# A change to a kernel

A Trainium2 kernel in Tile for eight cores. Each change is traced through the code before it is run; then its result is given, and at the end why.

## The inputs

From the reference program:

~~~python
D_MODEL = 1024
BATCH = 1
SEQ = 512
DEPTH = 1
N_ATTN_HEADS = 8
SUB_HEAD_DIM = 64
V_HEAD_DIM = 2 * SUB_HEAD_DIM
ATTN_WIDTH = N_ATTN_HEADS * V_HEAD_DIM
ROPE_THETA = 10000.0
Q_BLOCK = 128
LAMBDA_BASE = 0.8
LAMBDA_AMP = 0.6
LAMBDA_RATE = 0.3
LRU_WIDTH = 1024
LRU_BLOCKS = 8
LRU_BLOCK_DIM = LRU_WIDTH // LRU_BLOCKS
CONV_WIDTH = 4
CONV_PAD_LEFT = (CONV_WIDTH - 1) // 2
CONV_PAD_RIGHT = CONV_WIDTH - 1 - CONV_PAD_LEFT
LRU_C = 8.0
N_DIRECTIONS = 2
N_GATED_BRANCHES = 2
PROJ_WIDTH = 3 * ATTN_WIDTH + 2 * LRU_WIDTH + N_GATED_BRANCHES * D_MODEL
SPLIT_POINTS = (ATTN_WIDTH, 2 * ATTN_WIDTH, 3 * ATTN_WIDTH,
                3 * ATTN_WIDTH + LRU_WIDTH, 3 * ATTN_WIDTH + 2 * LRU_WIDTH)
N_GROUPS = 4
EXPERTS_PER_GROUP = 4
N_EXPERTS = N_GROUPS * EXPERTS_PER_GROUP
TOP_K_IN_GROUP = 2
EXPERT_HIDDEN = 512
TOKEN_BLOCK = 128
RMS_EPS = 1e-6
kernel_name = "hybrid_diffattn_rglru_hmoe_encoder"
~~~

The reference program's inputs, by name, type and shape, before any split over the cores:

~~~text
x: bfloat16 [1, 512, 1024]
norm1_gain: bfloat16 [1, 1024]
w_in: bfloat16 [1, 1024, 7168]
b_gates: bfloat16 [1, 2048]
q_norm_gain: bfloat16 [1, 64]
k_norm_gain: bfloat16 [1, 64]
lambda_q1: bfloat16 [1, 64]
lambda_k1: bfloat16 [1, 64]
lambda_q2: bfloat16 [1, 64]
lambda_k2: bfloat16 [1, 64]
attn_subln_gain: bfloat16 [1, 128]
w_attn_o: bfloat16 [1, 1024, 1024]
conv_w: bfloat16 [1, 4, 1024]
conv_b: bfloat16 [1, 1024]
lru_wa: bfloat16 [1, 2, 8, 128, 128]
lru_ba: bfloat16 [1, 2, 1024]
lru_wi: bfloat16 [1, 2, 8, 128, 128]
lru_bi: bfloat16 [1, 2, 1024]
lru_lambda: bfloat16 [1, 2, 1024]
w_lru_o: bfloat16 [1, 1024, 1024]
w_out: bfloat16 [1, 1024, 1024]
norm2_gain: bfloat16 [1, 1024]
w_group_router: bfloat16 [1, 1024, 4]
b_group_router: bfloat16 [1, 4]
w_expert_router: bfloat16 [1, 1024, 16]
b_expert_router: bfloat16 [1, 16]
w_expert_gate: bfloat16 [1, 16, 1024, 512]
w_expert_up: bfloat16 [1, 16, 1024, 512]
w_expert_down: bfloat16 [1, 16, 512, 1024]
~~~

## The kernel

This version passes the check below.

~~~python
import math
import numpy as np
import concourse.bass as bass
from concourse import mybir
F32 = mybir.dt.float32
F16 = mybir.dt.float16
BF = mybir.dt.bfloat16
I32 = mybir.dt.int32
ACT = mybir.ActivationFunctionType
ALU = mybir.AluOpType
AX = mybir.AxisListType
CORES = ("core_a", "core_b", "hbm")
GROUPS = [list(range(8))]
EPS = 1e-6
S = 512
C = 192
NS = 4 * C
HS = NS // 2
NT = NS // 128
D = 1024
def input_shard_spec():
    return {
        "lru_wa": (None, None, CORES, None, None),
        "lru_wi": (None, None, CORES, None, None),
        "lru_ba": (None, None, CORES),
        "lru_bi": (None, None, CORES),
        "lru_lambda": (None, None, CORES),
        "conv_w": (None, None, CORES),
        "conv_b": (None, CORES),
        "w_expert_gate": (None, None, None, ("core_b", "hbm")),
        "w_expert_up": (None, None, None, ("core_b", "hbm")),
        "w_expert_down": (None, None, ("core_b", "hbm"), None),
    }
def _tables():
    pos = np.arange(S, dtype=np.float32)
    inv = (10000.0 ** (-np.arange(0, 64, 2, dtype=np.float32) / 64)).astype(np.float32)
    ang = pos[:, None] * inv[None, :]
    cs = np.stack([np.cos(ang), np.sin(ang)]).astype(np.float32)
    return np.ascontiguousarray(cs.reshape(2, 4, 128, 32).transpose(2, 0, 1, 3))
def kernel(tc, ins, outs):
    nc = tc.nc
    V, A, P, T = nc.vector, nc.scalar, nc.gpsimd, nc.tensor
    out = outs[0]
    from contextlib import ExitStack
    with ExitStack() as st:
        sb = st.enter_context(tc.sbuf_pool(name="sb", bufs=1))
        psum = ExitStack()
        pp = psum.enter_context(tc.psum_pool(name="pp", bufs=8))
        front = ExitStack()
        fp = front.enter_context(tc.sbuf_pool(name="fp", bufs=1))
        wk = front.enter_context(tc.sbuf_pool(name="wk", bufs=2))
        def ps(dt=F32):
            return pp.tile([128, 512 if dt == F32 else 1024], dt, tag="ps", name="ps")
        pid = nc.sync.partition_id()
        vr1 = fp.tile([8, 128], BF, name="vr1")
        nc.scalar.dma_start(out=vr1[:], in_=ins["norm1_gain"][0].rearrange("(a b) -> a b", b=128))
        x_sb = fp.tile([128, 4, D], BF, tag="A8", name="x_sb")
        xin = ins["x"][0].rearrange("(t p) d -> p t d", p=128)
        for t in range(4):
            nc.sync.dma_start(out=x_sb[:, t, :], in_=xin[:, t, :])
        w_in = ins["w_in"][0]
        wq = fp.tile([128, 8, 8, 128], BF, tag="W", name="wq")
        def load_w(j):
            nc.sync.dma_start(
                out=wq[:, :, j, :],
                in_=w_in[:, bass.ds(pid * 128 + j * 1024, 128)].rearrange("(k p) n -> p k n", p=128),
            )
        id32 = sb.tile([128, 128], F32, name="id32")
        P.memset(id32[:], 0.0)
        P.affine_select(out=id32[:], in_=id32[:], compare_op=ALU.not_equal, fill=1.0, base=0, pattern=[[-1, 128]], channel_multiplier=1)
        idb = sb.tile([128, 128], BF, name="idb")
        P.memset(idb[:], 0.0)
        P.affine_select(out=idb[:], in_=idb[:], compare_op=ALU.not_equal, fill=1.0, base=0, pattern=[[-1, 128]], channel_multiplier=1)
        vr = fp.tile([16, 128], BF, name="vr")
        V.memset(vr[:], 0.0)
        pidg = nc.gpsimd.partition_id()
        lam_in = fp.tile([128, 6, 64], BF, name="lam_in")
        for i, n in enumerate(("q_norm_gain", "k_norm_gain")):
            nc.gpsimd.dma_start(out=lam_in[:, 4 + i, :], in_=ins[n][0].partition_broadcast(128))
        nc.gpsimd.dma_start(out=vr[0:4, :], in_=ins["conv_w"][0])
        nc.gpsimd.dma_start(out=vr[4:5, :], in_=ins["conv_b"][:, :])
        nc.gpsimd.dma_start(out=vr[5:7, :], in_=ins["lru_ba"][0])
        nc.gpsimd.dma_start(out=vr[7:9, :], in_=ins["lru_bi"][0])
        nc.gpsimd.dma_start(out=vr[9:11, :], in_=ins["lru_lambda"][0])
        bg = ins["b_gates"][0].rearrange("(a c) -> a c", a=2)
        nc.gpsimd.dma_start(out=vr[11:13, :], in_=bg[:, bass.ds(pidg * 128, 128)])
        nc.gpsimd.dma_start(out=vr[13:14, :], in_=ins["attn_subln_gain"][:, :])
        load_w(0)
        load_w(1)
        load_w(2)
        tabs = fp.tile([128, 2, 4, 32], F32, name="tabs")
        nc.sync.dma_start(out=tabs[:], in_=nc.inline_tensor(_tables(), name="ropetab")[:])
        load_w(3)
        lw = fp.tile([128, 2, 2, 128], BF, name="lw")
        nc.sync.dma_start(out=lw[:, 0], in_=ins["lru_wa"][0, :, 0].rearrange("d i o -> i d o"))
        nc.sync.dma_start(out=lw[:, 1], in_=ins["lru_wi"][0, :, 0].rearrange("d i o -> i d o"))
        load_w(4)
        load_w(5)
        load_w(6)
        for i, n in enumerate(("lambda_q1", "lambda_k1", "lambda_q2", "lambda_k2")):
            nc.sync.dma_start(out=lam_in[:, i, :], in_=ins[n][0].partition_broadcast(128))
        br = sb.tile([64, 20], BF, name="br")
        nc.sync.dma_start(out=br[:, 0:4], in_=ins["b_group_router"][0].partition_broadcast(64))
        nc.sync.dma_start(out=br[:, 4:20], in_=ins["b_expert_router"][0].partition_broadcast(64))
        x_own = sb.tile([64, D], BF, name="x_own")
        nc.sync.dma_start(out=x_own[:], in_=ins["x"][0, bass.ds(pid * 64, 64), :])
        n2g = sb.tile([128, 8], BF, name="n2g")
        nc.sync.dma_start(out=n2g[:], in_=ins["norm2_gain"][0].rearrange("(p k) -> p k", k=8))
        wr = sb.tile([128, 8, 20], BF, name="wr")
        nc.sync.dma_start(out=wr[:, :, 0:4], in_=ins["w_group_router"][0].rearrange("(p k) n -> p k n", k=8))
        nc.sync.dma_start(out=wr[:, :, 4:20], in_=ins["w_expert_router"][0].rearrange("(p k) n -> p k n", k=8))
        w_ao = sb.tile([128, 8, D], BF, name="w_ao")
        w_lo = sb.tile([128, 8, D], BF, name="w_lo")
        w_ou = sb.tile([128, 8, 8, 128], BF, name="w_ou")
        for w_sb, n in ((w_lo, "w_lru_o"), (w_ao, "w_attn_o")):
            src = ins[n][0].rearrange("(k p) n -> p k n", p=128)
            for h in range(2):
                nc.sync.dma_start(out=w_sb[:, 4 * h : 4 * h + 4], in_=src[:, 4 * h : 4 * h + 4])
        wg = sb.tile([128, 8, 8, 128], BF, name="wg")
        wu = sb.tile([128, 8, 8, 128], BF, name="wu")
        half = pid // 4
        def load_e(w_sb, n, h):
            src = ins[n][0].rearrange("(i a) (p k) n -> a p i k n", a=2, k=8)
            nc.sync.dma_start(out=w_sb[:, 2 * h : 2 * h + 2], in_=src[bass.ds(half, 1), :, 2 * h : 2 * h + 2].squeeze(0))
        for h in range(4):
            load_e(wg, "w_expert_gate", h)
        nc.scalar.preload_act_table_set("natural_log_exp_and_others")
        id16 = sb.tile([128, 128], F16, name="id16")
        V.tensor_copy(id16[:], id32[:])
        ones = sb.tile([128, 128], F32, name="ones")
        V.memset(ones[:], 1.0)
        eps_t = sb.tile([128, 1], F32, name="eps_t")
        V.memset(eps_t[:], EPS)
        tiny = sb.tile([128, 1], F32, name="tiny")
        V.memset(tiny[:], 1e-36)
        def rsqrt(dst, a, scale):
            pr = a.shape[0]
            A.activation(dst, a, ACT.Ln, bias=eps_t[:pr], scale=scale)
            return A.activation(dst, dst, ACT.Exp, scale=-0.5)
        def newton(y, a, scale):
            pr, n = a.shape
            g = wk.tile([128, 4], F32, tag="nwg", name="nwg")[:pr, :n]
            t = wk.tile([128, 4], F32, tag="nwt", name="nwt")[:pr, :n]
            V.tensor_scalar(g, a, -0.5 * scale, -0.5 * EPS, ALU.mult, ALU.add)
            V.tensor_tensor(t, y, y, ALU.mult)
            V.tensor_tensor(t, t, g, ALU.mult)
            V.scalar_tensor_tensor(y, t, 1.5, y, ALU.add, ALU.mult)
        ss = fp.tile([128, 4], F32, name="ss")
        xh = fp.tile([128, 8, S], F16, name="xh")
        xl = fp.tile([128, 8, S], F16, tag="B8", name="xl")
        def sumsq(t):
            junk = wk.tile([128, D], BF, tag="f", bufs=4, name="junk")
            A.activation(junk[:], x_sb[:, t, :], ACT.Square, accum_out=ss[:, t : t + 1])
        with tc.manual_schedule(engines={mybir.EngineType.Activation, mybir.EngineType.DVE, mybir.EngineType.PE}):
            pv = ps(BF)
            T.transpose(pv[:, 0:8], vr1[:], idb[0:8, 0:8])
            vg = fp.tile([128, 8], F32, name="vg")
            A.copy(vg[:], pv[:, 0:8])
            sumsq(0)
            sumsq(1)
            for k in range(8):
                p = ps(BF)
                for t in range(4):
                    T.transpose(p[:, t * 128 : t * 128 + 128], x_sb[:, t, k * 128 : k * 128 + 128], idb[:])
                A.activation(xh[:, k, :], p[:, 0:512], ACT.Copy, scale=vg[:, k : k + 1])
                V.scalar_tensor_tensor(xl[:, k, :], p[:, 0:512], vg[:, k : k + 1], xh[:, k, :], ALU.mult, ALU.subtract)
            sumsq(2)
            sumsq(3)
            rx = fp.tile([128, 4], F32, name="rx")
            rsqrt(rx[:], ss[:], 1.0 / D)
            newton(rx[:], ss[:], 1.0 / D)
        def proj_qk(t):
            p = ps()
            for k in range(8):
                for h, src in enumerate((xh, xl)):
                    T.matmul(p[:, 0:256], lhsT=src[:, k, t * 128 : t * 128 + 128], rhs=wq[:, k, 0:2, :].rearrange("p a b -> p (a b)"), start=(k == 0 and h == 0), stop=(k == 7 and h == 1))
            return p
        def proj_T(j):
            p = ps()
            for k in range(8):
                T.matmul(p[:], lhsT=wq[:, k, j, :], rhs=xh[:, k, :], start=(k == 0), stop=(k == 7))
            return p
        dg = fp.tile([128, 4, 128], F32, tag="dg", name="dg")
        for t in range(4):
            V.tensor_scalar(dg[:, t, :], id32[:], rx[:, t : t + 1], None, ALU.mult)
        ta = fp.tile([128, 4, 2, 2, 32], F32, name="ta")
        tb = fp.tile([128, 4, 2, 2, 32], F32, name="tb")
        gq = fp.tile([128, 2, 2, 32], F32, name="gq")
        P.tensor_scalar(gq[:, 0], lam_in[:, 4, :].rearrange("p (a b) -> p a b", a=2), 0.125, None, ALU.mult)
        P.tensor_copy(gq[:, 1], lam_in[:, 5, :].rearrange("p (a b) -> p a b", a=2))
        gqn = fp.tile([128, 2, 32], F32, name="gqn")
        P.tensor_scalar(gqn[:], gq[:, :, 1, :], -1.0, None, ALU.mult)
        for i in range(2):
            for h in range(2):
                P.tensor_tensor(ta[:, :, i, h, :], tabs[:, 0], gq[:, i, h, :].unsqueeze(1).to_broadcast([128, 4, 32]), ALU.mult)
                g = gq[:, i, 0, :] if h else gqn[:, i, :]
                P.tensor_tensor(tb[:, :, i, h, :], tabs[:, 1], g.unsqueeze(1).to_broadcast([128, 4, 32]), ALU.mult)
        vh = fp.tile([128, 4, 128], F16, name="vh")
        vl = fp.tile([128, 4, 128], F16, name="vl")
        ms = fp.tile([128, 4, 4], F32, name="ms")
        q0 = fp.tile([128, 4, 4, 64], F32, name="q0")
        QS = fp.tile([128, 4, 6, 128], F16, name="QS")
        fr = fp.tile([128, 4, 4], F32, name="fr")
        def norm(t, p):
            A.activation(q0[:, t].rearrange("p a b -> p (a b)"), p[:, 0:256], ACT.Copy, scale=rx[:, t : t + 1])
            sq = wk.tile([128, 4, 64], F32, name="sq")
            A.activation(sq[:].rearrange("p a b -> p (a b)"), p[:, 0:256], ACT.Square, scale=rx[:, t : t + 1])
            V.tensor_reduce(ms[:, t, :], sq[:], AX.X, ALU.add)
            return rsqrt(fr[:, t], ms[:, t, :], 1.0 / 64)
        def rope(t):
            newton(fr[:, t], ms[:, t, :], 1.0 / 64)
            qt = q0[:, t]
            V.tensor_tensor(qt, qt, fr[:, t].unsqueeze(2).to_broadcast([128, 4, 64]), ALU.mult)
            qv = qt.rearrange("p (i c) d -> p i c d", i=2)
            m1 = wk.tile([128, 2, 2, 64], F32, name="m1")
            m2 = wk.tile([128, 2, 2, 64], F32, name="m2")
            for h in range(2):
                for i in range(2):
                    P.tensor_tensor(m2[:, i, :, 32 * h : 32 * h + 32], qv[:, i, :, 32 - 32 * h : 64 - 32 * h], tb[:, t, i, h, :].unsqueeze(1).to_broadcast([128, 2, 32]), ALU.mult)
            V.tensor_tensor(m1[:], qv, ta[:, t].rearrange("p i a b -> p i (a b)").unsqueeze(2).to_broadcast([128, 2, 2, 64]), ALU.mult)
            V.tensor_tensor(m1[:], m1[:], m2[:], ALU.add)
            A.copy(QS[:, t, 0:2, 0:64], m1[:, 0])
            for c in range(2):
                P.tensor_copy(QS[:, t, 2 + c, :].rearrange("p (a b) -> p a b", a=2), m1[:, 1, c, :].unsqueeze(1).to_broadcast([128, 2, 64]))
            V.tensor_tensor(QS[:, t, 0:2, 64:128], m1[:, 0], QS[:, t, 0:2, 0:64], ALU.subtract)
            V.tensor_tensor(QS[:, t, 4:6, 0:64], m1[:, 1], QS[:, t, 2:4, 0:64], ALU.subtract)
            P.tensor_copy(QS[:, t, 4:6, 64:128], QS[:, t, 4:6, 0:64])
        logs = [norm(t, proj_qk(t)) for t in range(4)]
        pv2 = ps(BF)
        T.transpose(pv2[:, 0:16], vr[:], idb[0:16, 0:16])
        vc = fp.tile([128, 16], F32, name="vc")
        V.tensor_copy(vc[:], pv2[:, 0:16])
        cd = fp.tile([128, 4, 128], BF, name="cd")
        for j in range(4):
            P.tensor_scalar(cd[:, j, :], idb[:], vc[:, j : j + 1], None, ALU.mult)
        sp = fp.tile([128, 2], F32, name="sp")
        nl = fp.tile([128, 2], F32, name="nl")
        V.tensor_scalar(nl[:], vc[:, 9:11], -1.0, None, ALU.mult)
        al = fp.tile([128, 2], F32, name="al")
        V.tensor_tensor(al[:], nl[:], vc[:, 9:11], ALU.min)
        A.activation(sp[:], al[:], ACT.Exp)
        logs.append(A.activation(sp[:], sp[:], ACT.Ln, bias=1.0))
        pR = ps()
        T.matmul(pR[:], lhsT=ones[:], rhs=dg[:].rearrange("p a b -> p (a b)"), start=True, stop=True)
        with ExitStack() as after:
            for i in logs:
                after.enter_context(tc.issue_after(i.ins))
            pret = tc.keep_in_program_order(A.preload_act_table(ACT.Tanh))
        early = ExitStack()
        early.enter_context(tc.issue_after(pret.ins))
        R = fp.tile([128, S], F32, name="R")
        A.copy(R[:], pR[:])
        rope(0)
        lx = fp.tile([128, S + 3], F16, name="lx")
        V.memset(lx[:, 0:1], 0.0)
        V.memset(lx[:, S + 1 : S + 3], 0.0)
        pl = proj_T(3)
        V.tensor_tensor(lx[:, 1 : S + 1], pl[:], R[:], ALU.mult)
        V.scalar_tensor_tensor(sp[:], nl[:], 0.0, sp[:], ALU.max, ALU.add)
        sp4 = fp.tile([128, 2], F32, name="sp4")
        V.tensor_scalar(sp4[:], sp[:], 4.0, None, ALU.mult)
        sp4n = fp.tile([128, 2], F32, name="sp4n")
        V.tensor_scalar(sp4n[:], sp[:], -4.0, None, ALU.mult)
        hb = fp.tile([128, 8], F32, name="hb")
        V.tensor_scalar(hb[:, 0:8], vc[:, 5:13], 0.5, None, ALU.mult)
        pgate = [proj_T(5)]
        pvv = ps()
        def project_v(t):
            for k in range(8):
                for h, src in enumerate((xh, xl)):
                    T.matmul(pvv[:, t * 128 : t * 128 + 128], lhsT=src[:, k, t * 128 : t * 128 + 128], rhs=wq[:, k, 2, :], start=(k == 0 and h == 0), stop=(k == 7 and h == 1))
        project_v(0)
        project_v(1)
        pc = ps()
        for j in range(4):
            T.matmul(pc[:], lhsT=cd[:, j, :], rhs=lx[:, j : j + S], start=(j == 0), stop=(j == 3))
        xr = fp.tile([128, S], F16, name="xr")
        A.activation(xr[:], pc[:], ACT.Identity, bias=vc[:, 4:5])
        project_v(2)
        rope(1)
        rope(2)
        rope(3)
        lp = fp.tile([128, 2, 64], F32, name="lp")
        lamp = lam_in[:, 0:4, :].rearrange("p (a b) d -> p a b d", b=2)
        V.tensor_tensor(lp[:], lamp[:, :, 0, :], lamp[:, :, 1, :], ALU.mult)
        ls = fp.tile([128, 2], F32, name="ls")
        V.tensor_reduce(ls[:], lp[:], AX.X, ALU.add)
        le = fp.tile([128, 2], F32, name="le")
        A.activation(le[:], ls[:], ACT.Exp)
        lam_init = 0.8 - 0.6 * math.exp(-0.3 * 0)
        nlam = fp.tile([128, 1], F32, name="nlam")
        V.scalar_tensor_tensor(nlam[:], le[:, 1:2], -lam_init, le[:, 0:1], ALU.add, ALU.subtract)
        sg = fp.tile([128, 1], F32, name="sg")
        V.tensor_scalar(sg[:], vc[:, 13:14], 1.0 - lam_init, None, ALU.mult)
        LA = fp.tile([128, 4, S], F32, tag="A8", name="LA")
        LZ = fp.tile([128, 2, S], F32, name="LZ")
        ga = fp.tile([128, 8, 2, 64], F32, name="ga")
        def gate(i):
            gt = wk.tile([128, S], F32, tag="f", bufs=4, name="gt")
            V.tensor_tensor(gt[:], pgate[i][:], R[:], ALU.mult)
            ins_ = A.activation(gt[:], gt[:], ACT.Tanh, bias=hb[:, 6 + i : 7 + i], scale=0.5)
            P.tensor_scalar(ga[:, :, i, :], gt[:].rearrange("p (s f) -> p s f", s=8), 0.5, 0.5, ALU.mult, ALU.add)
            return ins_
        def recur(d):
            pa = ps()
            T.matmul(pa[:], lhsT=lw[:, 0, d, :], rhs=xr[:], start=True, stop=True)
            pi = ps()
            T.matmul(pi[:], lhsT=lw[:, 1, d, :], rhs=xr[:], start=True, stop=True)
            tha = wk.tile([128, S], F32, tag="f", bufs=4, name="tha")
            A.activation(tha[:], pa[:], ACT.Tanh, bias=hb[:, d : d + 1], scale=0.5)
            thi = wk.tile([128, S], F32, tag="f", bufs=4, name="thi")
            A.activation(thi[:], pi[:], ACT.Tanh, bias=hb[:, 2 + d : 3 + d], scale=0.5)
            A.activation(LA[:, d], tha[:], ACT.Exp, bias=sp4n[:, d : d + 1], scale=sp4n[:, d : d + 1])
            A.activation(LZ[:, d], tha[:], ACT.Tanh, bias=sp4[:, d : d + 1], scale=sp4[:, d : d + 1])
            a2 = wk.tile([128, S], F32, tag="f", bufs=4, name="a2")
            P.tensor_tensor(a2[:], LA[:, d], LA[:, d], ALU.mult)
            V.scalar_tensor_tensor(LA[:, 2 + d], thi[:], 1.0, xr[:], ALU.add, ALU.mult)
            V.scalar_tensor_tensor(LZ[:, d], a2[:], 1.0, LZ[:, d], ALU.add, ALU.mult)
        recur(0)
        gate(0)
        pg = proj_T(4)
        gg = fp.tile([128, S], F32, tag="dg", name="gg")
        V.tensor_tensor(gg[:], pg[:], R[:], ALU.mult)
        g2 = wk.tile([128, S], F32, tag="f", bufs=4, name="g2")
        P.tensor_tensor(g2[:], gg[:], gg[:], ALU.mult)
        recur(1)
        V.scalar_tensor_tensor(g2[:], g2[:], 1.0 / 0.044715, gg[:], ALU.add, ALU.mult)
        tg = A.activation(g2[:], g2[:], ACT.Tanh, scale=0.044715 * math.sqrt(2.0 / math.pi))
        pgate.append(proj_T(6))
        tgate = gate(1)
        QT = fp.tile([128, 6, S], F16, name="QT")
        for i in range(6):
            p = ps(F16)
            for t in range(4):
                T.transpose(p[:, t * 128 : t * 128 + 128], QS[:, t, i, :], id16[:])
            (A.copy if i % 2 else V.tensor_copy)(QT[:, i, :], p[:, 0:512])
        project_v(3)
        of = fp.tile([128, 4, 128], F32, name="of")
        V.tensor_tensor(of[:], pvv[:].rearrange("p (t d) -> p t d", t=4), rx[:].unsqueeze(2).to_broadcast([128, 4, 128]), ALU.mult)
        A.copy(vh[:].rearrange("p a b -> p (a b)"), of[:].rearrange("p a b -> p (a b)"))
        P.tensor_tensor(vl[:], of[:], vh[:], ALU.subtract)
        V.scalar_tensor_tensor(gg[:], g2[:], 1.0, gg[:], ALU.add, ALU.mult)
        early.close()
        with tc.issue_after(tg.ins), tc.issue_after(tgate.ins):
            pre = tc.keep_in_program_order(nc.scalar.preload_act_table_set("natural_log_exp_and_others"))
        def scores(qt):
            es = []
            sm = wk.tile([128, 2], F32, tag="sm", bufs=3, name="sm")
            for c in range(2):
                p = ps()
                for h in range(2):
                    T.matmul(p[:], lhsT=QT[:, c, qt * 128 : qt * 128 + 128], rhs=QT[:, 2 + 2 * h + c, :], start=(h == 0), stop=(h == 1))
                nm = wk.tile([128, 1], F32, tag="nm", bufs=4, name="nm")
                V.tensor_reduce(nm[:], p[:], AX.X, ALU.max, negate=True)
                e = wk.tile([128, S], F16, tag="e", bufs=6, name="e")
                A.activation(e[:], p[:], ACT.Exp, bias=nm[:], accum_out=sm[:, c : c + 1])
                es.append(e)
            return es, sm
        sy = fp.tile([128, 8, 2, 64], F16, name="sy")
        yy = fp.tile([128, S], F16, name="yy")
        mso = fp.tile([128, 4], F32, name="mso")
        ro = fp.tile([128, 4], F32, name="ro")
        poT = None
        PTs, rss = {}, {}
        def flip_e(qt):
            es, sm = st_[qt]
            p = ps(F16)
            for c in range(2):
                for kb in range(4):
                    T.transpose(p[:, c * 512 + kb * 128 : c * 512 + kb * 128 + 128], es[c][:, kb * 128 : kb * 128 + 128], id16[:])
            PT = wk.tile([128, 8, 128], F16, tag="PT", bufs=2, name="PT")
            V.tensor_copy(PT[:, 0:4].rearrange("p a b -> p (a b)"), p[:, 0:512])
            A.copy(PT[:, 4:8].rearrange("p a b -> p (a b)"), p[:, 512:1024])
            rs = wk.tile([128, 2], F32, tag="rs", bufs=4, name="rs")
            V.reciprocal(rs[:], sm[:])
            V.tensor_tensor(rs[:, 1:2], rs[:, 1:2], nlam[:], ALU.mult)
            PTs[qt], rss[qt] = PT, rs
        def values(qt):
            PT, rs = PTs[qt], rss[qt]
            po = ps()
            for c in range(2):
                for kb in range(4):
                    for h, v in enumerate((vh, vl)):
                        T.matmul(po[:, c * 128 : c * 128 + 128], lhsT=PT[:, c * 4 + kb, :], rhs=v[:, kb, :], start=(kb == 0 and h == 0), stop=(kb == 3 and h == 1))
            o0 = wk.tile([128, 128], F32, tag="o0", bufs=2, name="o0")
            A.activation(o0[:], po[:, 0:128], ACT.Copy, scale=rs[:, 0:1])
            V.scalar_tensor_tensor(of[:, qt, :], po[:, 128:256], rs[:, 1:2], o0[:], ALU.mult, ALU.add)
            oq = wk.tile([128, 128], F32, tag="oq", bufs=2, name="oq")
            A.activation(oq[:], of[:, qt, :], ACT.Square, accum_out=mso[:, qt : qt + 1])
            rsqrt(ro[:, qt : qt + 1], mso[:, qt : qt + 1], 1.0 / 128)
            V.tensor_scalar(of[:, qt, :], of[:, qt, :], ro[:, qt : qt + 1], None, ALU.mult)
        def a2a(dst, src, **kw):
            with tc.collective(replica_groups=GROUPS, shared_outs=[dst], sems=1) as cc:
                (recv,) = cc.sems
                inc = cc.remote_dma_broadcast_einops(dst, src, remote_sem=recv, **kw)
                cc.wait_inc(recv, inc, acquire=[dst])
        gr = sb.tile([128, 8, 128], F32, name="gr")
        yr_ = sb.tile([128, 8, 64], F16, name="yr_")
        sr = sb.tile([128, 8, 2, 64], F16, name="sr")
        order = ExitStack()
        order.enter_context(tc.issue_after(pre.ins))
        st_ = [scores(0)]
        LB = fp.tile([128, 2, S], F32, tag="B8", name="LB")
        st_.append(scores(1))
        w_or = fp.tile([128, 8, D], BF, tag="W", name="w_or")
        src = ins["w_out"][0].rearrange("(k p) n -> p k n", p=128)
        for h in range(2):
            nc.sync.dma_start(out=w_or[:, 4 * h : 4 * h + 4], in_=src[:, 4 * h : 4 * h + 4])
        for h in range(4):
            load_e(wu, "w_expert_up", h)
        selt = np.zeros((2, 4, 2, 128), np.float16)
        for b in range(2):
            for a in range(2):
                selt[a, 2 * b + a, b] = 1.0
        sel = sb.tile([4, 2, 128], F16, name="sel")
        nc.sync.dma_start(out=sel[:], in_=nc.inline_tensor(selt, name="seltab")[:][bass.ds(half, 1)].squeeze(0))
        cols = np.zeros((128, 2, 128), np.float16)
        for i in range(64):
            for h in range(2):
                cols[i, 0, h * 64 + i + 1 : h * 64 + 64] = 1.0
                cols[i, 1, h * 64 + i] = 1.0
        cst = sb.tile([128, 2, 128], F16, name="cst")
        nc.sync.dma_start(out=cst[:], in_=nc.inline_tensor(cols, name="coltab")[:])
        ldup, iidup = cst[0:64, 0, :], cst[0:64, 1, :]
        ihalf = sb.tile([64, 2, 128], F16, name="ihalf")
        V.memset(ihalf[:], 0.0)
        for h in range(2):
            V.tensor_copy(ihalf[:, h, 64 * h : 64 * h + 64], iidup[:, 0:64])
        rows = np.zeros((1, 32), np.float16)
        rows[0] = np.repeat(np.arange(4) * C, 8)
        base16 = sb.tile([1, 32], F16, name="base16")
        nc.sync.dma_start(out=base16[:], in_=nc.inline_tensor(rows, name="basetab")[:])
        kp = np.ones((4, 8), np.float32)
        kp[:, 0] = 0.0
        keep = sb.tile([128, 32], F32, name="keep")
        nc.sync.dma_start(out=keep[:], in_=nc.inline_tensor(kp.reshape(32), name="keeptab")[:].partition_broadcast(128))
        tk = np.arange(NS, dtype=np.float32).reshape(NT, 128).T.copy()
        tokid = sb.tile([128, NT], F32, name="tokid")
        nc.sync.dma_start(out=tokid[:], in_=nc.inline_tensor(tk, name="toktab")[:])
        ones16 = sb.tile([128, 128], F16, name="ones16")
        V.memset(ones16[:], 1.0)
        for k in range(8):
            P.tensor_copy(w_ou[:, k], w_or[:, k].rearrange("p (d j) -> p j d", j=8))
        def root(d):
            A.activation(LZ[:, d], LZ[:, d], ACT.Ln, bias=tiny[:], scale=1.0)
            A.activation(LZ[:, d], LZ[:, d], ACT.Exp, scale=0.5)
            V.tensor_tensor(LA[:, 2 + d], LA[:, 2 + d], LZ[:, d], ALU.mult)
            h, a_, u_ = LB[:, d], LA[:, d], LA[:, 2 + d]
            if d == 1:
                h, a_, u_ = h[:, ::-1], a_[:, ::-1], u_[:, ::-1]
            V.tensor_tensor_scan(h, a_, u_, 0.0, ALU.mult, ALU.add)
        def send_part(qt):
            p = ps()
            T.transpose(p[:, 0:128], of[:, qt, :], id32[:])
            pv_ = p[:, 0:128].rearrange("p (s f) -> p s f", s=2)
            s_ = slice(2 * qt, 2 * qt + 2)
            A.activation(sy[:, s_, 0, :], pv_, ACT.Copy, scale=sg[:])
            V.scalar_tensor_tensor(sy[:, s_, 1, :], pv_, sg[:], sy[:, s_, 0, :], ALU.mult, ALU.subtract)
        flip_e(0)
        st_.append(scores(2))
        root(0)
        flip_e(1)
        values(0)
        st_.append(scores(3))
        flip_e(2)
        values(1)
        root(1)
        send_part(0)
        flip_e(3)
        values(2)
        send_part(1)
        values(3)
        V.tensor_tensor(LB[:, 0], LB[:, 0], LB[:, 1], ALU.add)
        V.scalar_tensor_tensor(yy[:], LB[:, 0], 0.25, gg[:], ALU.mult, ALU.mult)
        a2a(gr[:], ga[:].rearrange("p s a f -> p s (a f)"), rearrange="R P S F -> S P R F")
        a2a(yr_[:], yy[:].rearrange("p (s f) -> p s f", s=8), rearrange="R P S F -> S P R F")
        send_part(2)
        send_part(3)
        a2a(sr[:].rearrange("p r h f -> p r (h f)"), sy[:].rearrange("p s h f -> p s (h f)"), rearrange="R P S F -> S P R F")
        order.close()
        front.close()
        sb = st.enter_context(tc.sbuf_pool(name="bp", bufs=1, reuse_waits="tile"))
        wk = st.enter_context(tc.sbuf_pool(name="wk2", bufs=2, reuse_waits="tile"))
        wd = sb.tile([128, 8, D], BF, name="wd")
        for h in range(2):
            V.tensor_copy(wd[0:1, 4 * h, 0:2], sr[0:1, 0, 1, 0:2])
        src = ins["w_expert_down"][0].rearrange("(i a) h d -> a h i d", a=2)
        for h in range(2):
            nc.sync.dma_start(out=wd[:, 4 * h : 4 * h + 4], in_=src[bass.ds(half, 1), :, 4 * h : 4 * h + 4].squeeze(0))
        zero16 = sb.tile([1, 128], F16, name="zero16")
        V.memset(zero16[:], 0.0)
        iota = sb.tile([128, NS], F16, name="iota")
        nc.sync.dma_start(out=iota[:], in_=nc.inline_tensor(np.arange(NS, dtype=np.float16), name="iotab")[:].partition_broadcast(128))
        sgt = np.zeros((4, 4, 128), np.float16)
        for g in range(4):
            sgt[g, g] = 1.0
        selg = sb.tile([4, 4, 128], F16, name="selg")
        nc.sync.dma_start(out=selg[:], in_=nc.inline_tensor(sgt, name="selgtab")[:])
        n2 = sb.tile([128, 8], F32, name="n2")
        V.tensor_copy(n2[:], n2g[:])
        wrf = sb.tile([128, 8, 20], F32, name="wrf")
        V.tensor_tensor(wrf[:], wr[:], n2[:].unsqueeze(2).to_broadcast([128, 8, 20]), ALU.mult)
        brf = sb.tile([64, 20], F32, name="brf")
        V.tensor_copy(brf[:], br[:])
        pao = [ps(), ps()]
        plo = ps()
        for m in range(8):
            for r in range(8):
                T.matmul(plo[:, m * 64 : m * 64 + 64], lhsT=w_lo[:, r, m * 128 : m * 128 + 128], rhs=yr_[:, r, :], start=(r == 0), stop=(r == 7))
        mg = sb.tile([128, 8, 64], F32, tag="mg", name="mg")
        mg2 = sb.tile([128, 8, 64], F32, tag="mg2", name="mg2")
        V.tensor_tensor(mg2[:], plo[:].rearrange("p (m f) -> p m f", m=8), gr[:, :, 64:128], ALU.mult)
        mh = sb.tile([128, 2, 8, 64], F16, name="mh")
        px = [ps(), ps()]
        for i in range(2):
            for j in range(4):
                T.matmul(px[i][:, j * 64 : j * 64 + 64], lhsT=x_own[:].rearrange("t (p j) -> t j p", j=8)[:, 4 * i + j, :], rhs=idb[0:64, 0:64], start=(j == 0), stop=False)
        def attn_o(q):
            for m in range(4 * q, 4 * q + 4):
                for r in range(8):
                    for h in range(2):
                        T.matmul(pao[q][:, m % 4 * 64 : m % 4 * 64 + 64], lhsT=w_ao[:, r, m * 128 : m * 128 + 128], rhs=sr[:, r, h, :], start=(r == 0 and h == 0), stop=(r == 7 and h == 1))
            s_ = slice(4 * q, 4 * q + 4)
            V.tensor_tensor(mg[:, s_], pao[q][:, 0:256].rearrange("p (m f) -> p m f", m=4), gr[:, s_, 0:64], ALU.mult)
            V.tensor_tensor(mg[:, s_], mg[:, s_], mg2[:, s_], ALU.add)
            A.copy(mh[:, 0, s_], mg[:, s_])
            V.tensor_tensor(mh[:, 1, s_], mg[:, s_], mh[:, 0, s_], ALU.subtract)
        def w_out(q, i):
            for j in range(4):
                for m in range(4 * q, 4 * q + 4):
                    for h in range(2):
                        T.matmul(px[i][:, j * 64 : j * 64 + 64], lhsT=w_ou[:, m, 4 * i + j, :], rhs=mh[:, h, m, :], start=False, stop=(j == 3 and m == 7 and h == 1))
        order = ExitStack()
        order.enter_context(tc.manual_schedule(engines={mybir.EngineType.Activation, mybir.EngineType.DVE, mybir.EngineType.PE}))
        attn_o(0)
        attn_o(1)
        w_out(0, 0)
        w_out(0, 1)
        x2 = sb.tile([128, 8, 64], F32, name="x2")
        x2q = sb.tile([128, 8, 64], F32, tag="mg2", name="x2q")
        xqs = sb.tile([128, 2, 64], F32, name="xqs")
        for i in range(2):
            w_out(1, i)
            s_ = slice(4 * i, 4 * i + 4)
            pv_ = px[i][:, 0:256].rearrange("p (j f) -> p j f", j=4)
            A.activation(x2q[:, s_], pv_, ACT.Square)
            V.tensor_copy(x2[:, s_], pv_)
            V.tensor_reduce(xqs[:, i], x2q[:, s_].rearrange("p j f -> p f j"), AX.X, ALU.add)
        x2g = sb.tile([128, 8, 64], F32, tag="mg", name="x2g")
        P.tensor_tensor(x2g[:], x2[:], n2[:].unsqueeze(2).to_broadcast([128, 8, 64]), ALU.mult)
        plg = ps()
        for j in range(8):
            T.matmul(plg[0:64, 0:20], lhsT=x2[:, j, :], rhs=wrf[:, j, :], start=(j == 0), stop=(j == 7))
        pn = ps()
        pn1 = ps()
        for i in range(2):
            T.matmul(pn1[0:64, 0:2], lhsT=xqs[:, i], rhs=ones[:, 0:2], start=(i == 0), stop=(i == 1))
        for i in range(2):
            T.matmul(pn[:, 0:64], lhsT=ones[:], rhs=xqs[:, i], start=(i == 0), stop=(i == 1))
        n1 = sb.tile([64, 1], F32, name="n1")
        rsqrt(n1[:], pn1[0:64, 0:1], 1.0 / D)
        nr = sb.tile([128, 64], F32, name="nr")
        rsqrt(nr[:], pn[:, 0:64], 1.0 / D)
        lg = sb.tile([64, 20], F32, name="lg")
        V.scalar_tensor_tensor(lg[:], plg[0:64, 0:20], n1[:], brf[:], ALU.mult, ALU.add)
        gmx = sb.tile([64, 1], F32, name="gmx")
        V.tensor_reduce(gmx[:], lg[:, 0:4], AX.X, ALU.max)
        gm = sb.tile([64, 4], F16, name="gm")
        V.tensor_scalar(gm[:], lg[:, 0:4], gmx[:], None, ALU.is_equal)
        h2 = sb.tile([128, 8, 64], BF, name="h2")
        V.tensor_tensor(h2[:], x2g[:], nr[:].unsqueeze(1).to_broadcast([128, 8, 64]), ALU.mult)
        psum.close()
        pp = st.enter_context(tc.psum_pool(name="pp2", bufs=1, reuse_waits="tile"))
        gp = [pp.tile([128, 512], F32, name=f"gp{i}") for i in range(2)]
        up = [pp.tile([128, 512], F32, name=f"up{i}") for i in range(2)]
        sm4 = [pp.tile([128, 512], F32, name=f"sm{i}") for i in range(4)]
        turn = [0]
        def ps(dt=F32):
            t_ = sm4[turn[0] % 4]
            turn[0] += 1
            return t_ if dt == F32 else t_.bitcast(dt)
        h2s = sb.tile([128, 8, 64], BF, name="h2s")
        gma = sb.tile([64, 8, 4], F16, name="gma")
        with tc.collective(replica_groups=GROUPS, shared_outs=[gma[:], h2s[:]], sems=2) as cc:
            s0, s1 = cc.sems
            i0 = cc.remote_dma_broadcast_einops(gma[:], gm[:], remote_sem=s0, repeat="R P F -> S P R F")
            i1 = cc.remote_dma_broadcast_einops(h2s[:], h2[:], remote_sem=s1, rearrange="R P S F -> S P R F")
            cc.wait_inc(s0, i0, acquire=[gma[:]])
            cc.wait_inc(s1, i1, acquire=[h2s[:]])
        ngm = sb.tile([64, 1], F32, name="ngm")
        V.tensor_scalar(ngm[:], gmx[:], -1.0, None, ALU.mult)
        ge = sb.tile([64, 4], F32, name="ge")
        gs = sb.tile([64, 1], F32, name="gs")
        A.activation(ge[:], lg[:, 0:4], ACT.Exp, bias=ngm[:], accum_out=gs[:])
        es = sb.tile([64, 4, 4], F32, name="es")
        V.tensor_tensor(es[:], lg[:, 4:20].rearrange("p (g e) -> p g e", g=4), gm[:].unsqueeze(2).to_broadcast([64, 4, 4]), ALU.mult)
        el = sb.tile([64, 4], F32, name="el")
        V.tensor_reduce(el[:], es[:].rearrange("p g e -> p e g"), AX.X, ALU.add)
        t1m = sb.tile([64, 1], F32, name="t1m")
        V.tensor_reduce(t1m[:], el[:], AX.X, ALU.max)
        k1 = sb.tile([64, 4], F32, name="k1")
        V.tensor_scalar(k1[:], el[:], t1m[:], None, ALU.is_equal)
        e2 = sb.tile([64, 4], F32, name="e2")
        V.scalar_tensor_tensor(e2[:], k1[:], -1e30, el[:], ALU.mult, ALU.add)
        t2m = sb.tile([64, 1], F32, name="t2m")
        V.tensor_reduce(t2m[:], e2[:], AX.X, ALU.max)
        k2 = sb.tile([64, 4], F32, name="k2")
        V.tensor_scalar(k2[:], e2[:], t2m[:], None, ALU.is_equal)
        dt = sb.tile([64, 1], F32, name="dt")
        V.tensor_tensor(dt[:], t2m[:], t1m[:], ALU.subtract)
        ex = sb.tile([64, 1], F32, name="ex")
        A.activation(ex[:], dt[:], ACT.Exp)
        x2t = sb.tile([64, 128, 8], F16, name="x2t")
        for h in range(2):
            p = ps()
            for j in range(4):
                T.transpose(p[0:64, j * 128 : j * 128 + 128], x2[:, 4 * h + j, :], id32[:])
            A.copy(x2t[:, :, 4 * h : 4 * h + 4], p[0:64, :].rearrange("p (j d) -> p d j", j=4))
        pk = ps()
        pkr = pk[:, 0:96].rearrange("p (a g r) -> p a g r", a=3, g=4)
        gmv = gma[:].rearrange("p r g -> p g r")
        T.matmul(pk[:, 0:32], lhsT=ones16[0:1, :], rhs=base16[0:1, :], start=True, stop=False)
        T.matmul(pk[:, 0:32], lhsT=ldup[:], rhs=gmv, start=False, stop=True)
        T.matmul(pk[:, 32:64], lhsT=ones16[0:64, :], rhs=gmv, start=True, stop=True)
        T.matmul(pk[:, 64:96], lhsT=iidup[:], rhs=gmv, start=True, stop=True)
        incl = sb.tile([128, 4, 8], F32, name="incl")
        sl1 = sb.tile([128, 4, 8], F32, name="sl1")
        mxg = sb.tile([128, 1], F32, name="mxg")
        ov = sb.tile([128, 1], F32, name="ov")
        sl = sb.tile([128, 4], F32, name="sl")
        dsl = sb.tile([128, 4], F32, name="dsl")
        gw = sb.tile([64, 1], F32, name="gw")
        w1 = sb.tile([64, 1], F32, name="w1")
        w2 = sb.tile([64, 1], F32, name="w2")
        c4 = sb.tile([64, 4], F32, name="c4")
        c4h = sb.tile([64, 4], F16, name="c4h")
        V.reciprocal(gw[:], gs[:])
        V.tensor_scalar(w1[:], ex[:], 1.0, None, ALU.add)
        V.tensor_tensor_scan(incl[:].rearrange("p g r -> p (g r)"), keep[:], pk[:, 32:64], 0.0, ALU.mult, ALU.add)
        V.reciprocal(w1[:], w1[:])
        V.tensor_tensor(sl1[:], incl[:], pkr[:, 1], ALU.subtract)
        V.tensor_reduce(mxg[:], incl[:, :, 7], AX.X, ALU.max)
        V.tensor_tensor(sl1[:], sl1[:], pkr[:, 0], ALU.add)
        V.tensor_tensor(w1[:], w1[:], gw[:], ALU.mult)
        V.tensor_tensor(sl1[:], sl1[:], pkr[:, 2], ALU.mult)
        V.tensor_scalar(ov[:], mxg[:], float(C), None, ALU.is_gt)
        for h in range(2):
            V.tensor_reduce(sl[64 * h : 64 * h + 64, :], sl1[64 * h : 64 * h + 64].rearrange("p g (t h) -> p h t g", h=2)[:, h], AX.X, ALU.add)
        V.tensor_tensor(w2[:], w1[:], ex[:], ALU.mult)
        V.tensor_tensor(dsl[:], tokid[:, 0:4], sl[:], ALU.subtract)
        V.tensor_scalar(c4[:], k1[:], w1[:], None, ALU.mult)
        V.scalar_tensor_tensor(sl[:], dsl[:], ov[:], sl[:], ALU.mult, ALU.add)
        V.scalar_tensor_tensor(c4h[:], k2[:], w2[:], c4[:], ALU.mult, ALU.add)
        Pm = sb.tile([128, 4, NS], F16, name="Pm")
        for h in range(2):
            for t in range(4):
                V.tensor_scalar(Pm[:, t, h * HS : h * HS + HS], iota[:, h * HS : h * HS + HS], sl[:, t : t + 1], None, ALU.is_equal)
        ri = sb.tile([1, 5], I32, name="ri")
        V.tensor_scalar(ri[0:1, 0:4], incl[0:1, :, 7], 1.0, float(C), ALU.max, ALU.min)
        V.tensor_copy(ri[0:1, 4:5], ov[0:1, :])
        c4a = sb.tile([64, 8, 4], F16, name="c4a")
        hs = sb.tile([128, 8, NS], BF, name="hs")
        x2r = sb.tile([64, 8, 128], F16, name="x2r")
        block = ExitStack()
        cc = block.enter_context(tc.collective(replica_groups=GROUPS, shared_outs=[c4a[:], hs[:], x2r[:]], sems=4))
        def send(i, dst, src, **kw):
            inc = cc.remote_dma_broadcast_einops(dst, src, remote_sem=cc.sems[i], **kw)
            cc.wait_inc(cc.sems[i], inc, acquire=[dst])
        send(0, c4a[:], c4h[:], repeat="R P F -> S P R F")
        h2k = sb.tile([128, 4, 128], BF, name="h2k")
        p = ps(BF)
        for t in range(4):
            T.transpose(p[:, t * 128 : t * 128 + 128], h2s[:, 2 * t : 2 * t + 2, :].rearrange("p r f -> p (r f)"), idb[:])
        A.copy(h2k[:].rearrange("p a b -> p (a b)"), p[:, 0:512])
        hso = [sb.tile([128, HS], BF, name=f"hso{h}") for h in range(2)]
        for h in range(2):
            for t in range(4):
                T.matmul(gp[h][:, 0:HS], lhsT=h2k[:, t, :], rhs=Pm[:, t, h * HS : h * HS + HS], start=(t == 0), stop=(t == 3))
            A.copy(hso[h][:], gp[h][:, 0:HS])
            send(1 + h, hs[:, :, h * HS : h * HS + HS], hso[h][:], repeat="R P F -> S P R F")
        send(3, x2r[:], x2t[:].rearrange("p d j -> p (d j)").rearrange("p (s f) -> p s f", s=8), rearrange="R P S F -> S P R F")
        block.close()
        dg = sb.tile([128, 4, 128], F16, name="dg")
        for t in range(4):
            P.tensor_scalar(dg[:, t, :], id16[:], sl[:, t : t + 1], None, ALU.mult)
        A.preload_act_table(ACT.Silu)
        p = ps()
        T.matmul(p[:, 0:32], lhsT=iidup[:], rhs=c4a[:].rearrange("p r e -> p (r e)"), start=True, stop=True)
        c4k = sb.tile([128, 4, 4], F16, name="c4k")
        gmk = sb.tile([128, 4, 4], F16, name="gmk")
        for c_, d_ in ((c4k, p[:, 0:32].rearrange("p (t h e) -> p h t e", h=2, e=4)), (gmk, pkr[:, 2].rearrange("p g (t h) -> p h t g", h=2))):
            for h in range(2):
                s_ = slice(64 * h, 64 * h + 64)
                V.tensor_copy(c_[s_], d_[s_, h])
        for d in gp + up:
            V.memset(d[:, 0:HS], 0.0)
        why = "the values are clamped to the bounds when they are written"
        _, wv = nc.values_load_multi_w_load_instructions(ri[0:1, 0:4], engines=[mybir.EngineType.PE], min_val=1, max_val=C, skip_runtime_bounds_check_because=why)
        for g in range(4):
            T.move_shape([T.shape_register(g)], [[(1, wv[g])]])
        regs = [T.shape_register(g) for g in range(4)]
        ovr = nc.values_load(ri[0:1, 4:5], engines=[mybir.EngineType.PE, mybir.EngineType.Activation, mybir.EngineType.DVE], min_val=0, max_val=1, skip_runtime_bounds_check_because=why)
        ovd = nc.values_load(ri[0:1, 4:5], engines=[mybir.EngineType.DVE], min_val=0, max_val=1, skip_runtime_bounds_check_because=why)
        hidf = sb.tile([128, 8, S], BF, tag="hf", name="hidf")
        ytf = w_lo[:].rearrange("p a b -> p (a b)")[:, 0 : 8 * S].rearrange("p (j s) -> p j s", j=8)
        gmb = sb.tile([128, S], BF, name="gmb")
        gms = sb.tile([4, S], F16, name="gms")
        def dense(q):
            for w, d in ((wg, gp[0]), (wu, up[0])):
                for k in range(8):
                    T.matmul(d[:], lhsT=w[:, q, k, :], rhs=hs[:, k, 0:S], start=(k == 0), stop=(k == 7))
            A.activation(hidf[:, q, :], gp[0][:], ACT.Silu)
            V.tensor_tensor(hidf[:, q, :], up[0][:], hidf[:, q, :], ALU.mult)
        with tc.If(ovr > 0):
            for q in range(6):
                dense(q)
        c4s = sb.tile([4, NS], F16, name="c4s")
        cb = sb.tile([128, 2, NS], BF, name="cb")
        for h in range(2):
            p = ps()
            s_ = slice(h * HS, h * HS + HS)
            for t in range(4):
                T.matmul(p[0:4, 0:HS], lhsT=c4k[:, t, :], rhs=Pm[:, t, s_], start=(t == 0), stop=(t == 3))
            A.copy(c4s[:, s_], p[0:4, 0:HS])
        for h in range(2):
            s_ = slice(h * HS, h * HS + HS)
            for b in range(2):
                p = ps()
                T.matmul(p[:, 0:HS], lhsT=sel[:, b, :], rhs=c4s[:, s_], start=True, stop=True)
                (A.copy if b else V.tensor_copy)(cb[:, b, s_], p[:, 0:HS])
        psl = ps()
        slr = sb.tile([128, S], F16, name="slr")
        PT = sb.tile([128, NT, S], F16, name="PT")
        for t in range(4):
            T.matmul(psl[:, t * 128 : t * 128 + 128], lhsT=ones16[:], rhs=dg[:, t, :], start=True, stop=True)
        hid = sb.tile([128, 2, NS], BF, name="hid")
        for h in range(2):
            s_ = slice(h * HS, h * HS + HS)
            for b in range(2):
                for w, d in ((wg, gp[h]), (wu, up[h])):
                    for i in range(2):
                        g = 2 * h + i
                        o_ = slice(i * C, i * C + C)
                        for k in range(8):
                            T.matmul(d[:, o_].shape_from_register(regs[g]), lhsT=w[:, 2 * g + b, k, :], rhs=hs[:, k, g * C : g * C + C].shape_from_register(regs[g]), start=(k == 0), stop=(k == 7))
                sg_ = wk.tile([128, HS], F32, tag="sg_", bufs=2, name="sg_")
                A.activation(sg_[:], gp[h][:, 0:HS], ACT.Silu)
                uu = wk.tile([128, HS], F32, tag="uu", bufs=2, name="uu")
                V.tensor_tensor(uu[:], sg_[:], cb[:, b, s_], ALU.mult)
                V.tensor_tensor(hid[:, b, s_], up[h][:, 0:HS], uu[:], ALU.mult)
                if h + b == 0:
                    A.copy(slr[:], psl[:])
                    for u in range(NT):
                        P.tensor_scalar(PT[:, u, :], slr[:], tokid[:, u : u + 1], None, ALU.is_equal)
                if 2 * h + b in (1, 2):
                    for d in sm4[2 * (2 * h + b) - 2 : 2 * (2 * h + b)]:
                        V.memset(d[:, 0:HS], 0.0)
        with tc.If(ovr > 0):
            for q in range(6, 8):
                dense(q)
            for t in range(4):
                T.matmul(sm4[0][0:4, :], lhsT=gmk[:, t, :], rhs=Pm[:, t, 0:S], start=(t == 0), stop=(t == 3))
            V.tensor_copy(gms[:], sm4[0][0:4, :])
            for q in range(8):
                if q % 2 == 0:
                    T.matmul(sm4[1][:], lhsT=selg[:, q // 2, :], rhs=gms[:], start=True, stop=True)
                    V.tensor_copy(gmb[:], sm4[1][:])
                V.tensor_tensor(hidf[:, q, :], hidf[:, q, :], cb[:, q % 2, 0:S], ALU.mult)
                V.tensor_tensor(hidf[:, q, :], hidf[:, q, :], gmb[:], ALU.mult)
            for j in range(8):
                for q in range(8):
                    T.matmul(sm4[j % 4][:], lhsT=wd[:, q, j * 128 : j * 128 + 128], rhs=hidf[:, q, :], start=(q == 0), stop=(q == 7))
                V.tensor_copy(ytf[:, j, :], sm4[j % 4][:])
        order.close()
        acc = [up[0], gp[0], sm4[0], sm4[1]]
        yt = [sb.tile([128, 8, C], BF, name=f"yt{g}") for g in range(4)]
        ys = sb.tile([128, NT, 128], BF, name="ys")
        yr = [sb.tile([128, 8, HS], BF, name=f"yr{h}") for h in range(2)]
        order = ExitStack()
        order.enter_context(tc.manual_schedule(engines={mybir.EngineType.PE}))
        n = 0
        block = ExitStack()
        cc = block.enter_context(tc.collective(replica_groups=GROUPS, shared_outs=[yr[0][:], yr[1][:]], sems=4))
        for g in range(4):
            for q in range(4):
                y_ = sm4[n % 4]
                for i in range(2):
                    j = 2 * q + i
                    for b in range(2):
                        T.matmul(y_[:, i * C : i * C + C].shape_from_register(regs[g]), lhsT=wd[:, 2 * g + b, j * 128 : j * 128 + 128], rhs=hid[:, b, g * C : g * C + C].shape_from_register(regs[g]), start=(b == 0), stop=(b == 1))
                (A.copy if n % 2 else V.tensor_copy)(yt[g][:, 2 * q : 2 * q + 2, :].rearrange("p j s -> p (j s)"), y_[:, 0:HS])
                n += 1
            w_ = min(C, S - g * C)
            if w_ > 0:
                with tc.If(ovd > 0):
                    V.tensor_copy(yt[g][:, :, 0:w_], ytf[:, :, g * C : g * C + w_])
            send(g, yr[g // 2][:, :, g % 2 * C : g % 2 * C + C], yt[g][:], rearrange="R P S F -> S P R F")
        block.close()
        def total(u):
            h, v = divmod(u, NT // 2)
            s_ = slice(v * 128, v * 128 + 128)
            pq = (gp[1], up[1])[h]
            for r in range(8):
                T.matmul(pq[:, s_], lhsT=yr[h][:, r, s_], rhs=idb[:], start=(r == 0), stop=(r == 7))
            (A.copy if u % 2 else V.tensor_copy)(ys[:, u, :], pq[:, s_])
        def place(u, t):
            T.matmul(acc[t][:, 0:128], lhsT=PT[:, u, t * 128 : t * 128 + 128], rhs=ys[:, u, :], start=False, stop=(u == NT - 1))
        for t in range(4):
            for h in range(2):
                T.matmul(acc[t][:, 0:128], lhsT=ihalf[:, h, :], rhs=x2r[:, 2 * t + h, :], start=(h == 0), stop=False)
        for u in range(NT - 2):
            total(u)
        for u in range(NT - 3):
            for t in range(4):
                place(u, t)
        for u in range(NT - 2, NT):
            total(u)
        for t in range(4):
            for u in range(NT - 3, NT):
                place(u, t)
        order.close()
        ft = sb.tile([128, 4, 128], BF, name="ft")
        fa = sb.tile([128, 4, 8, 128], BF, tag="hf", name="fa")
        with tc.collective(replica_groups=GROUPS, shared_outs=[fa[:]], sems=4) as cc:
            incs = []
            for t in range(4):
                (A.copy if t % 2 else V.tensor_copy)(ft[:, t, :], acc[t][:, 0:128])
                incs.append(cc.remote_dma_broadcast_einops(fa[:, t], ft[:, t], remote_sem=cc.sems[t], repeat="R p d -> S p R d"))
            for t in range(4):
                cc.wait_inc(cc.sems[t], incs[t], acquire=[fa[:, t]])
        for h in range(2):
            s_ = slice(2 * h, 2 * h + 2)
            nc.sync.dma_start(out=out[0].rearrange("(t p) d -> p t d", p=128)[:, s_], in_=fa[:, s_].rearrange("p t r d -> p t (r d)"))
~~~

## The check

Each version is built for the chip and then run in the instruction-level simulator with its race detector on. The run must end, and the outputs must be finite and agree with the reference within bounds. A version can fail by a data race, a semaphore race, a deadlock, NaN or inf, wrong values, a read of memory that it has not written, or a refusal by the build. The simulator fills memory that was never written with NaN and refuses most reads of bytes that still belong to an earlier tile. Tile gives a tile its slot at its first write; tiles of one tag take their slots in the order in which the code first writes them, while other ready work may be reordered; a deadlock over slots is found when the kernel is built.

## Change 1, to the kernel above

~~~diff
--- before.py
+++ after.py
@@ -1,6 +1,7 @@
 import math
 import numpy as np
 import concourse.bass as bass
+from concourse.libnrt import PhysicalAddress, get_dma_mask_from_physical, logical_to_physical_core_id
 from concourse import mybir
 F32 = mybir.dt.float32
 F16 = mybir.dt.float16
@@ -680,7 +681,9 @@
             send(1 + h, hs[:, :, h * HS : h * HS + HS], hso[h][:], repeat="R P F -> S P R F")
         send(3, x2r[:], x2t[:].rearrange("p d j -> p (d j)").rearrange("p (s f) -> p s f", s=8), rearrange="R P S F -> S P R F")
         block.close()
-        dg = sb.tile([128, 4, 128], F16, name="dg")
+        fa = sb.tile([128, 4, 8, 128], BF, name="fa")
+        P.memset(fa[:], 0.0)
+        dg = sb.tile([128, 4, 128], F16, tag="dg", name="dg")
         for t in range(4):
             P.tensor_scalar(dg[:, t, :], id16[:], sl[:, t : t + 1], None, ALU.mult)
         A.preload_act_table(ACT.Silu)
@@ -703,7 +706,7 @@
         ovd = nc.values_load(ri[0:1, 4:5], engines=[mybir.EngineType.DVE], min_val=0, max_val=1, skip_runtime_bounds_check_because=why)
         hidf = sb.tile([128, 8, S], BF, tag="hf", name="hidf")
         ytf = w_lo[:].rearrange("p a b -> p (a b)")[:, 0 : 8 * S].rearrange("p (j s) -> p j s", j=8)
-        gmb = sb.tile([128, S], BF, name="gmb")
+        gmb = sb.tile([128, S], BF, tag="gmb", name="gmb")
         gms = sb.tile([4, S], F16, name="gms")
         def dense(q):
             for w, d in ((wg, gp[0]), (wu, up[0])):
@@ -729,7 +732,7 @@
                 T.matmul(p[:, 0:HS], lhsT=sel[:, b, :], rhs=c4s[:, s_], start=True, stop=True)
                 (A.copy if b else V.tensor_copy)(cb[:, b, s_], p[:, 0:HS])
         psl = ps()
-        slr = sb.tile([128, S], F16, name="slr")
+        slr = sb.tile([128, S], F16, tag="dg", name="slr")
         PT = sb.tile([128, NT, S], F16, name="PT")
         for t in range(4):
             T.matmul(psl[:, t * 128 : t * 128 + 128], lhsT=ones16[:], rhs=dg[:, t, :], start=True, stop=True)
@@ -819,15 +822,20 @@
             for u in range(NT - 3, NT):
                 place(u, t)
         order.close()
-        ft = sb.tile([128, 4, 128], BF, name="ft")
-        fa = sb.tile([128, 4, 8, 128], BF, tag="hf", name="fa")
+        ft = sb.tile([128, 4, 128], BF, tag="gmb", name="ft")
         with tc.collective(replica_groups=GROUPS, shared_outs=[fa[:]], sems=4) as cc:
-            incs = []
             for t in range(4):
                 (A.copy if t % 2 else V.tensor_copy)(ft[:, t, :], acc[t][:, 0:128])
-                incs.append(cc.remote_dma_broadcast_einops(fa[:, t], ft[:, t], remote_sem=cc.sems[t], repeat="R p d -> S p R d"))
-            for t in range(4):
-                cc.wait_inc(cc.sems[t], incs[t], acquire=[fa[:, t]])
+            for arm in tc.SwitchCoreId([mybir.EngineType.Pool]):
+                rank = arm.logical % 8
+                cores = [logical_to_physical_core_id(arm.logical - rank + r, arm.node_id_4) for r in range(8)]
+                to = PhysicalAddress.from_phys(cores[0])
+                masks = [get_dma_mask_from_physical(c, cores[0]) for c in cores]
+                for t in range(4):
+                    cc.remote_dma(fa[:, t, rank, :], ft[:, t, :], remote_sem=cc.sems[t], pid=to.pnc, routing_id=to.rid, dma_engine_mask=masks[rank])
+                if rank == 0:
+                    for t in range(4):
+                        cc.wait_inc(cc.sems[t], sum(m.bit_count() for m in masks), acquire=[fa[:, t]])
         for h in range(2):
             s_ = slice(2 * h, 2 * h + 2)
             nc.sync.dma_start(out=out[0].rearrange("(t p) d -> p t d", p=128)[:, s_], in_=fa[:, s_].rearrange("p t r d -> p t (r d)"))
~~~

### Trace

1. The diff, hunk by hunk.
   - Import: three names from `concourse.libnrt`.
   - After `block.close()`: `fa` [128,4,8,128] BF becomes its own tile in pool `bp` under tag `fa`, zeroed by `P.memset`. `dg` gets the explicit tag "dg".
   - `gmb` gets tag "gmb".
   - `slr` moves to tag "dg".
   - Tail: `ft` moves to tag "gmb", and the old `fa` under tag "hf" goes. The broadcast einops and the four waits on every core are replaced by a Pool `SwitchCoreId`. Each rank sends `ft[:, t, :]` to `fa[:, t, rank, :]` on `cores[0]`, and only rank 0 waits.

2. Slot "dg". `dg` is 4·128·2 = 1024 bytes, and `slr` is 512·2 = 1024. Can `slr` overwrite `dg` too early? `dg` is read only by `T.matmul(psl[:, t * 128 ...], rhs=dg[:, t, :])`, t = 0..3. `A.copy(slr[:], psl[:])` reads all four results, so it already follows the last reader. No cycle: the PE work that fills `psl` does not need `slr`. Closed.

3. Slot "gmb". `gmb` is 512·2 = 1024 bytes, and `ft` is 4·128·2 = 1024. `gmb` is written and read only in the second `tc.If(ovr > 0)`. `ft` is first written from `acc[t]`, after the last `place`. The code's first writes come in that order, and `gmb`'s readers do not depend on `ft`. Closed.

4. `P.memset(fa[:], 0.0)`: GpSimd writing SBUF is legal, and `fa` is not in PSUM. It covers 4·8·128 = 4096 bf16 per partition, the whole tile. The read by the output DMAs on a core that receives nothing therefore meets zeros, not NaN. Pool neighbours are the earlier collective's sends and the `dg` scalings; neither touches `fa`.

5. Can a remote write to core 0 meet that memset? `fa` is named in `shared_outs=[fa[:]]`, so the memset is an earlier local access of a declared shared output, as `hidf`'s accesses to the shared slot were before. The handshake's own code is not printed. No race follows from the printed lines.

6. Semaphores. For t = 0, rank r sends with `masks[r]`, and core 0 waits on `cc.sems[0]` for the sum of the eight bit counts. The same holds for t = 1, 2 and 3, each with its own semaphore. The wait asks for the full total, so no seven senders can satisfy it if each adds its mask's bit count. How `remote_dma` counts is not printed. Ranks 1 to 7 receive nothing and wait for nothing. No excess wait is visible.

7. Slices: `fa[:, t, rank, :]` for t = 0, rank 0 is bytes 0..255 of the row; for t = 1, rank 3 it starts at (8+3)·256 = 2816; for t = 3, rank 7 it starts at 31·256 = 7936 and ends at 8192. Source and destination are both [128,128] BF. They are disjoint and in bounds.

8. Output contents. Core 0 has all eight column blocks. Cores 1..7 run the same `nc.sync.dma_start(out=out[0]...)` on a zeroed `fa`. Whether the check compares the outputs of those cores is not printed. If it does, they hold zeros, far from the reference. Open risk.

9. Space. `fa` formerly cost nothing beyond `hidf`'s 8192 bytes under "hf". Now it adds 8192, and the two shared tags save 1024 each. Is there room for 6144 more? Bytes per partition, with small tiles rounded to 32.
   - Outer pool: `w_ao`, `w_lo`, `w_ou`, `wg`, `wu` at 16384 each = 81920. `gr` 4096, `yr_` 1024, `sr` 2048, `x_own` 2048 = 9216. `id32`, `ones`, `sel`, `cst`, `ihalf` at 512 = 2560. `idb`, `id16`, `ones16` at 256 = 768. `wr` 320, `br` 64, `n2g` 32, `eps_t` 32, `tiny` 32, `base16` 64, `keep` 128, `tokid` 32 = 704. Sum 95168.
   - `bp` before, first part: `wd` 16384, `zero16` 256, `iota` 1536, `selg` 1024, `n2` 32, `wrf` 640, `brf` 96, `mg`, `mg2`, `mh`, `x2` at 2048, `xqs` 512 = 28672. `n1` 32, `nr` 256, `lg` 96, `gmx` 32, `gm` 32, `h2` 1024, `h2s` 1024, `gma` 64 = 2560. The twelve tiles `ngm` to `ex`: 416. `x2t` 2048. `incl` to `c4h`: 544. Running sum 34240.
   - `bp` before, second part: `Pm` 6144, `ri` 32, `c4a` 64, `hs` 12288, `x2r` 2048, `h2k` 1024, `hso` 1536, `dg` 1024, `c4k` and `gmk` 64 = 24224, giving 58464. `hf` 8192, `gmb` 1024, `gms` 1024, `c4s` 1536, `cb` 3072, `slr` 1024, `PT` 6144, `hid` 3072 = 25088, giving 83552. `yt` 12288, `ys` 1536, `yr` 12288, `ft` 1024 = 27136, giving 110688.
   - `wk2`: `sg_` and `uu`, two buffers of 1536 each = 6144.
   - Before: 95168 + 110688 + 6144 = 212000.

10. The Trainium skill's SBUF page gives trn2 224 KiB active, less 16 KiB of descriptor scratch, so about 208 KiB, which is 212992 bytes. The kernel before stood at 212000, 992 bytes under. After: 212000 + 8192 − 2048 = 218144, which is 5152 over. Could a live tile be missed as freed? `front.close()` has already given back `fp` and the first `wk`, which are not in the sum. `bp` and `wk2` stay open on `st` to the end, and so does the outer pool. With `bufs=1`, each tag keeps its own slot; `hf` is still held by `hidf`, and `fa` no longer shares it. The other reuses (`mg`, `mg2`, `ytf` inside `w_lo`) are counted once. The overrun stands if the limit is the stated one.

11. Ranking. The space excess is met at the build, before any instruction runs, and does not depend on schedule. The zeros on cores 1..7 come next, and depend on which outputs are compared. Slots, slices and semaphore totals show no fault. The two shared tags recover only 2 KiB of an 8 KiB growth against less than 1 KiB of slack, so the forecast is a refusal for lack of SBUF. The doubt is that the usable size is given as approximate.

Verdict before the run: the build refuses it (chance of passing: 29 in 100).

### Result

The version was refused by the build.

~~~text
ValueError: Not enough space for pool "wk2" with 6 kb per partition, max_allocated=0 in MemoryType.SB. There was 0.8125 kb per partition left
Pool allocated at kernel.py:549
~~~

## Trying a fix

Steps 9 and 10 found it: with `fa` out of "hf", 0.8125 kb remains where "wk2" needs 6, so 5.1875 kb is missing. `w_ao` is last read in `attn_o(1)`; its 16384 bytes can hold the four `yt` tiles, 12288 bytes, as `w_lo` holds `ytf`.

~~~diff
--- before.py
+++ after.py
@@ -777,5 +777,5 @@
         order.close()
         acc = [up[0], gp[0], sm4[0], sm4[1]]
-        yt = [sb.tile([128, 8, C], BF, name=f"yt{g}") for g in range(4)]
+        yt = [w_ao[:].rearrange("p a b -> p (a b)")[:, g * 8 * C : (g + 1) * 8 * C].rearrange("p (j s) -> p j s", j=8) for g in range(4)]
         ys = sb.tile([128, NT, 128], BF, name="ys")
         yr = [sb.tile([128, 8, HS], BF, name=f"yr{h}") for h in range(2)]
~~~

Pool "bp" shrinks by 12 kb, so 12.8125 kb remain and 6.8125 after "wk2". The four views are disjoint, end at element 6144 of 8192, and follow every matmul on `w_ao`. The shared outputs keep their own tiles. The new risk is a view as source of `send`. What the refusal hid may still show: the counts of `remote_dma`, and zeros on cores 1 to 7 if their outputs are compared. Chance of passing: 71 in 100.

The patched version passed the check.

The run confirms that the four views close the shortage and that a view serves as source of `send`; it was not run on a chip. The patch cures the fault and keeps all of the change. It gives up little: `yt` now waits for the last matmul on `w_ao`, long past by then. Moving only two of the `yt` tiles, 6144 bytes, would also cover the 5312 missing, though no run tested that.

## Why change 1 failed

The rule that decides the case, that all pools open together must fit in one partition, comes from the message; the sizes come from the code. Before the change the tag "hf" protected these lines: `fa` took over the slot of `hidf` and cost nothing extra. The error names `wk2`, whose tiles the change leaves alone, because the growth in `bp`, 8192 bytes less the two shared slots of 1024, left too little for it.

On a chip. The build refuses this version, so no program exists and nothing reaches a chip.

The trace in hindsight. Steps 9 and 10 decided it; the tile sum of 212000 recounts correctly. Step 10 is false in "992 bytes under" and "5152 over": by the message the slack before was 832 bytes and the overrun 5312. The 160 bytes between lie in no printed tile; the step's limit of 212992 came from a size the Trainium skill gives as approximate. Step 11's doubt about that size is settled. The open risk of step 8, zeros on cores 1 to 7, is also in the patched version, so the check accepts it. Steps 5 and 6 rested on handshake and counting code that is not printed; the patched version keeps those lines and passes. Step 6 goes too far in saying that ranks 1 to 7 "wait for nothing": the output DMAs after the arms wait on every core for the largest count announced in any arm, and the join pads the other arms up to it, so that wait is met and the step's conclusion holds.

To carry over. When a change takes a tile out of a shared tag in a nearly full SBUF, add up in bytes every pool open at the same time, set the freed slots against the new one, and leave a margin for bytes that no printed tile accounts for.
